# A change to a kernel

A Trainium2 kernel in raw Bass. Each change is traced through the code before it is run; then its result is given, and at the end why.

## The inputs

From the reference program:

~~~python
D_MODEL = 1024
BATCH = 1
SEQ = 256
DEPTH = 2
HEAD_DIM = 64
N_HEADS_A = D_MODEL // (2 * HEAD_DIM)
N_HEADS_B = D_MODEL // (2 * HEAD_DIM)
N_HEADS_C = D_MODEL // (2 * HEAD_DIM)
A_WIDTH = N_HEADS_A * HEAD_DIM
B_WIDTH = N_HEADS_B * HEAD_DIM
HYB_IN = 3 * A_WIDTH + 3 * B_WIDTH + N_HEADS_B
DIFF_QK = 2 * N_HEADS_C * HEAD_DIM
DIFF_V = N_HEADS_C * 2 * HEAD_DIM
D_FF = 2816
CONV_WIDTH = 3
ROPE_THETA = 10000.0
DILATED_PATTERNS = ((128, 1), (512, 4), (2048, 16))
BLOCK_Q = 128
NORM_EPS = 1e-6
SUBLN_EPS = 1e-5
N_EVEN = (DEPTH + 1) // 2
N_ODD = DEPTH // 2
CHUNK = 64
Q_BLOCK = 128
EPS = 1e-6
A_HEADS = 8
A_NOPE = 64
A_ROPE = 32
A_VDIM = 64
A_QLORA = 256
A_KVLORA = 128
B_HEADS = 4
B_DIM = 64
POOL_WINDOWS = (2, 4, 8, 16)
POOL_CH = 64
A_WIDTH_2 = A_HEADS * A_VDIM
B_WIDTH_2 = B_HEADS * B_DIM
C_WIDTH = len(POOL_WINDOWS) * POOL_CH
D_MIX = A_WIDTH_2 + B_WIDTH_2 + C_WIDTH
A_IN = A_QLORA + A_KVLORA + A_ROPE
B_IN = 3 * B_WIDTH_2
D_IN = A_IN + B_IN + C_WIDTH
def setup_inputs(seed=0):
    out = dict(first_inputs(seed))
    for name, value in second_inputs(seed + 1).items():
        if name != "x":
            out[name + "_2"] = value
    return out
def setup_inputs(seed=0):
    import zlib
    import numpy as np
    out = dict(_drawn_inputs(seed))
    spreads = {}
    factors = {'q_norm_g_2': 5.3,
     'kv_norm_g_2': 3.049,
     'final_g_2': 21.821,
     'pool_scale_2': 2.824,
     'b_group_2': 15.222}
    for name, (base, spread) in spreads.items():
        noise = np.random.default_rng([zlib.crc32(name.encode()), seed]).standard_normal(out[name].shape)
        drawn = base * np.exp(spread * noise) if base else spread * noise
        out[name] = __import__('jax').numpy.asarray(drawn.astype(out[name].dtype))
    for name, factor in factors.items():
        out[name] = (out[name] * factor).astype(out[name].dtype)
    return out
~~~

## The kernel

This version passes the check below. Parts that the changes do not touch are left out, as marked.

~~~python
import math
import numpy as np
import concourse.bass as bass
from concourse import mybir
from contextlib import ExitStack
F32 = mybir.dt.float32
F32R = mybir.dt.float32r
ALU = mybir.AluOpType
ACT = mybir.ActivationFunctionType
AX = mybir.AxisListType
P = 128
S = 256
NT = S // P
D = 1024
KT = D // P
HD = 64
# ... lines 17 to 26 left out
AHEAD = 2
NEG = -1e30
EPS = 1e-6
# ... lines 30 to 32 left out
MLA_SCALE = float(MLA_QK) ** -0.5
# ... lines 34 to 87 left out
SMALL, SMALL_N = _columns([
# ... lines 89 to 103 left out
HALVES = {False: [(0, 0), (0, 1), (1, 0), (1, 1)], True: [(0, 0), (1, 0), (0, 1), (1, 1)]}
# ... lines 105 to 109 left out
def build(nc, x, stream, router, small, const, fgain, out):
    es = ExitStack()
    with es:
        def sb(name, shape, dt=F32):
            return es.enter_context(nc.sbuf_tensor(name, shape, dt))
        def sem(name):
# ... lines 116 to 159 left out
        dT = rope_b[0:HD, :, :].rearrange("p t d -> p (t d)").rearrange("p (g s) -> p g s", g=4)
# ... lines 161 to 163 left out
        sml = sb("small_sb", [P, SMALL_N])
# ... lines 165 to 169 left out
        msq = sb("msq", [P, 16])
        cssq = sb("c_ssq", [P, 4])
        crs = sb("c_rstd", [P, 4])
        hss = sb("head_ssq", [P, 16])
        hrs = sb("head_rstd", [P, 16])
        gain_sub = sb("gain_sub", [P, 1])
        gained_ssq = sb("gained_ssq", [P, NT, 2])
        both_rstd = sb("both_rstd", [P, NT])
# ... lines 178 to 183 stand in the diff
        f_w = [s[:, i * S:(i + 1) * S] for s, i in ((spare_c, 1), (spare_c, 2), (spare_s, 0), (spare_s, 1),
                                                    (spare_c, 0), (spare_s, 2))]
        rope_flat, stick_flat = (a[:, :, :].rearrange("p t d -> p (t d)") for a in (rope_a, sT))
# ... lines 187 to 223 left out
        route_i = sb("route_integers", [P, 32], mybir.dt.int32)
        zero = sb("zero", [P, P], F32R)
        B = [es.enter_context(nc.psum_tensor(f"bank{i}", [P, 512], F32)) for i in range(8)]
# ... lines 227 to 233 stand in the diff
        pool_step = sem("pool_step")
        t_done, t_high, t_low = map(sem, ("t_done", "t_high_ready", "t_low_ready"))
        h_ready, bank_done = sem("h_ready"), sem("bank_done")
        dve_step, act_step = sem("dve_step"), sem("act_step")
        qk_tok_ready, qk_tr, qkT_ready, v_ready = map(sem, ("qk_tok_ready", "qk_transposed", "qkT_ready", "v_ready"))
        rows_done, fmask_ready = sem("forget_rows_done"), sem("forget_mask_ready")
        f_z, f_neg, f_ln, negc_ready = map(sem, ("forget_z_ready", "forget_neg_ready", "forget_ln_ready", "neg_c_ready"))
        s_done, nm_ready, p_ready, p_tr, pT_ready, pv_done, o_done = map(sem, (
            "scores_done", "neg_max_ready", "probs_ready", "probs_transposed", "probsT_ready", "pv_done", "o_done"))
        hss_ready, hrs_ready, lam_sum, lam_exp = map(sem, ("head_ssq_ready", "head_rstd_ready", "lam_sum", "lam_exp"))
        row_done, row_ready, gate_ready = map(sem, ("rstd_row_done", "rstd_row_ready", "gate_ready"))
        conv_init, conv_ready, silu_ready, hid_ready, g_high, g_low = map(sem, (
            "conv_init", "conv_ready", "silu_ready", "hid_ready", "hid_high_ready", "hid_low_ready"))
        m_silu, m_hid, m_tr, m_turned = map(sem, (
            "expert_silu_ready", "expert_hid_ready", "expert_hid_transposed", "expert_hid_turned"))
        zero_ready = sem("zero_ready")
        slot_in = [[sem(f"expert_part_in{i}_{half}") for half in range(2)] for i in range(SLOTS)]
        part_used = sem("expert_part_used")
        lanes_ready, place_done, pick_ready, turner_ready, spread_done, spread_ready, comb_ready, route_ready = map(sem, (
            "lanes_ready", "places_done", "pick_ready", "turner_ready", "spread_done", "spread_ready", "combine_ready",
            "route_ready"))
        tok_high_ready, tok_low_ready, gx_done, x_even, x_odd = map(sem, (
            "tok_high_ready", "tok_low_ready", "slots_gathered", "slots_even_ready", "slots_odd_ready"))
        ys_half_done, ys_high_ready, ys_ready, sc_done = map(sem, (
            "result_half_done", "result_high_ready", "result_ready", "scatter_done"))
        over_turn = [sem(f"overflow_turn{l}") for l in range(LAYERS)]
        over_in = [sem(f"overflow_chunk_in{l}") for l in range(LAYERS)]
        c_ssq_ready, c_rstd_ready, c_tok_ready, mla_group, mla_q_copied = map(sem, (
            "c_ssq_ready", "c_rstd_ready", "c_tok_ready", "mla_group_done", "mla_q_copied"))
        z_done, na_ready, nexp_ready, ln_ready, sp_ready, cum_done, d_ready, a_ready, spv_done = map(sem, (
            "stick_z_done", "stick_na_ready", "stick_exp_ready", "stick_ln_ready", "stick_sp_ready", "stick_cum_done",
            "stick_d_ready", "stick_a_ready", "stick_pv_done"))
        pool_d, pool_dT, pool_y = map(sem, ("pool_d_done", "pool_dT_ready", "pool_y_done"))
        router_in, router_high, router_low = map(sem, ("router_in", "router_high_ready", "router_low_ready"))
        r_products, r_bias = sem("router_products_done"), sem("router_bias_done")
        r_sub, r_exp, r_dif, r_exp2 = map(sem, (
            "router_sub_ready", "router_exp_ready", "router_dif_ready", "router_exp2_ready"))
        block = es.enter_context(nc.Block())
        def cs(name, a=0, b=None):
            lo, hi = CONST[name]
            return con[:, lo + a:hi if b is None else lo + b]
        def ps(name, a=0, b=None):
            lo, hi = SMALL[name]
            return sml[:, lo + a:hi if b is None else lo + b]
        ident = cs("ident")
        @block.sync
        def _(sync):
# ... lines 281 to 291 stand in the diff
            sync.dma_start(con[:, CONST_HEAD:], const[:, CONST_HEAD:]).then_inc(const_in, 16)
            sync.dma_start(fg[:, :], fgain[0]).then_inc(fg_in, 16)
            sync.dma_start(both_gain[:, :], fgain[0][0:1, :].rearrange("a (k p) -> p (a k)", p=P),
                           allow_slow_non_contiguous=True).then_inc(gain_in, 16)
# ... lines 296 to 304 left out
            def load_part(l, i):
# ... lines 306 to 316 left out
                elif at == 12:
                    sync.wait_ge(ssq_ready, 4 * (7 + 2 * l))
# ... lines 319 to 343 left out
        def _(pool):
            step = [0]
            def link(ins):
                step[0] += 1
                ins.then_inc(pool_step, 1)
                pool.wait_ge(pool_step, step[0])
            pool.wait_ge(head_in, 16)
            norm = [0]
            def rms(by_half=False, final=False, latent=False):
                order = HALVES[by_half]
                norm[0] += 1
                for t in range(NT):
                    pool.wait_ge(ssq_ready, 4 * norm[0] - 3 + order.index((t, 1)))
                    link(nc.gpsimd.tensor_scalar(msq[:, t:t + 1], ssq[:, t, 0:1], ssq[:, t, 1:2], EPS, ALU.add, ALU.add))
                    nc.gpsimd.tensor_tensor(rstd[:, t:t + 1], msq[:, t:t + 1], cs("minus_half", 0, 1), ALU.pow)\
# ... lines 359 to 378 stand in the diff
            pool.wait_ge(const_in, 16)
            for j in range(8):
                pool.wait_ge(hss_ready, j + 1)
                cols = slice(2 * j, 2 * j + 2)
                link(nc.gpsimd.tensor_scalar(msq[:, cols], hss[:, cols], 1.0 / P, SUB_EPS, ALU.mult, ALU.add))
                nc.gpsimd.tensor_tensor(hrs[:, cols], msq[:, cols], cs("minus_half", 0, 2), ALU.pow).then_inc(hrs_ready, 1)
            rms(True)
            rms(False, True)
            for l in range(LAYERS):
                if l:
                    pool.wait_ge(part_used, last_part(14) + 1)
                pool.dma_start(router_raw, router[l]).then_inc(router_in, 16)
                if l:
# ... lines 392 to 401 stand in the diff
                    for e in range(NE):
                        pool.wait_ge(over_turn[l], 3 + 12 * e if e else 1)
# ... lines 404 to 407 left out
        def _(act):
            step = [0]
            norm = [0]
            def link(ins):
                step[0] += 1
                ins.then_inc(act_step, 1)
                act.wait_ge(act_step, step[0])
            def split(c, off=0):
                u = c % RING
                if S_LAYER[1] <= c < S_LAYER[1] + RING:
                    act.wait_ge(part_used, last_part(RING + u) + 1)
                if c >= RING or not isinstance(off, int):
                    act.wait_ge(chunk_used, off * RING + (c - RING + 1))
                n = WIDTH.get(c, CH) // 2
                for half in range(2):
                    cols = slice(half * n, half * n + n)
                    act.wait_ge(half_in[u][half], (off + c // RING) * 16 + 16)
                    nc.scalar.activation(wh[:, u, cols], raw[:, u, cols], ACT.Copy).then_inc(w_high, 1)
            def rms(additions, by_half=False, pieces=range(4)):
                for i, (t, half) in enumerate(HALVES[by_half]):
# ... lines 428 to 434 left out
                    nc.scalar.activation(tok[:, t, cols], h[:, t, cols], ACT.Square, scale=float(D) ** -0.5,
                                         accum_out=ssq[:, t, half:half + 1]).then_inc(ssq_ready, 1)
            def squares_of_gained():
                for i, (t, half) in enumerate(HALVES[False]):
                    act.wait_ge(gained_ready, i + 1)
                    cols = slice(half * 512, half * 512 + 512)
                    nc.scalar.activation(tok[:, t, cols], v[:, t, cols], ACT.Square, scale=float(D) ** -0.5,
                                         accum_out=gained_ssq[:, t, half:half + 1]).then_inc(ssq_ready, 1)
# ... lines 443 to 458 left out
            def copy_v(c, banks, at, factor=None, norm=None):
                act.wait_ge(chunk_used, c + 1)
                if factor is not None:
                    act.wait_ge(rstd_ready, 2 * norm + 2)
                for t in range(NT):
                    scale = 1.0 if factor is None else factor[:, t:t + 1]
                    nc.scalar.activation(v[:, t, at:at + 512], B[banks + t][:, :], ACT.Copy, scale=scale).then_inc(v_ready, 1)
# ... lines 466 to 498 left out
            def plain(c0, n):
                for c in range(c0, c0 + n):
                    split(c + AHEAD)
# ... lines 502 to 539 left out
            def moe(l):
# ... lines 541 to 593 left out
                    act.wait_ge(turn_is, 3 + 12 * NE)
                if l + 1 < LAYERS:
                    split(S_LAYER[l + 1])
# ... lines 597 to 606 stand in the diff
            act.wait_ge(f_neg, 1)
            link(nc.scalar.activation(f_w[2], f_w[1], ACT.Exp))
            nc.scalar.activation(f_w[3], f_w[2], ACT.Ln, bias=1.0).then_inc(f_ln, 1)
# ... lines 610 to 612 left out
            plain(C_HYB_OUT, 3)
# ... lines 614 to 621 left out
            split(C_FFN[0] - 1 + AHEAD)
# ... lines 623 to 635 left out
            plain(C_DIFF_OUT, 3)
            ffn_high(1)
            split(C_FFN[1] - 1 + AHEAD)
            glu(1)
            for l in range(LAYERS):
                c0 = S_LAYER[l]
                factor, norm = ((both_rstd, 5), (rstd, 7))[l]
                if l == 0:
                    raw_high(t_layer(0, 0), 4, lambda k: both_gain[:, k:k + 1], c0 - 1)
                    plain(c0, 1)
                    squares_of_gained()
                    plain(c0 + 1, 1)
                else:
                    high(t_layer(l, 0), xh, lambda k: ps("norm1_g", l * KT + k, l * KT + k + 1), c0)
                    rms(5 + 2 * l)
                    plain(c0, 2)
                act.wait_ge(chunk_used, c0 + 2)
                for t in range(NT):
                    for j, (a, b) in enumerate(((0, 256), (256, 384))):
                        ins = nc.scalar.activation(c_tok[:, t, a:b], B[t][:, a:b], ACT.Square,
                                                   accum_out=cssq[:, 2 * t + j:2 * t + j + 1])
                ins.then_inc(c_ssq_ready, 1)
# ... lines 658 to 667 left out
                def mla_plain(i, at, with_v):
# ... lines 669 to 671 left out
                    for t in range(NT):
                        src = B[first + t][:, 0:512 if with_v else 384].rearrange("p (a d) -> p a d", a=4)
                        if with_v:
                            nc.scalar.activation(v[:, t, 256 * (i % 2):256 * (i % 2) + 256].rearrange("p (a d) -> p a d", a=4),
                                                 src[:, :, HD:2 * HD], ACT.Copy).then_inc(v_ready, 1)
                        nc.scalar.activation(mla_tok[i % 2][:, t, :].rearrange("p (a d) -> p a d", a=4)[:, :, 0:HD],
                                             src[:, :, 0:HD], ACT.Copy).then_inc(mla_q_copied, 1)
# ... lines 679 to 713 left out
                act.wait_ge(rstd_ready, 2 * (6 + 2 * l) + 2)
# ... lines 715 to 721 left out
        def _(dve):
            step = [0]
            tt, ts, stt = nc.vector.tensor_tensor, nc.vector.tensor_scalar, nc.vector.scalar_tensor_tensor
            def link(ins):
                step[0] += 1
                ins.then_inc(dve_step, 1)
                dve.wait_ge(dve_step, step[0])
            def split(c, off=0, halves=range(2)):
                u = c % RING
                if S_LAYER[1] <= c < S_LAYER[1] + RING:
                    dve.wait_ge(part_used, last_part(2 * RING + u) + 1)
                n = WIDTH.get(c, CH) // 2
                for half in halves:
                    cols = slice(half * n, half * n + n)
                    dve.wait_ge(w_high, off * (2 * RING) + (2 * c + half + 1))
                    tt(wl[:, u, cols], raw[:, u, cols], wh[:, u, cols].bitcast(F32), ALU.subtract).then_inc(w_low, 1)
            def plain(c0, n):
                for c in range(c0, c0 + n):
                    split(c + AHEAD)
            def normed(n):
                dve.wait_ge(rstd_ready, 2 * n + 1)
                ts(tok[:, 0, :], h[:, 0, :], rstd[:, 0:1], None, ALU.mult).then_inc(tok_ready, 1)
                dve.wait_ge(rstd_ready, 2 * n + 2)
                for half in range(2):
                    cols = slice(half * 512, half * 512 + 512)
                    ts(tok[:, 1, cols], h[:, 1, cols], rstd[:, 1:2], None, ALU.mult).then_inc(tok_ready, 1)
# ... lines 748 to 755 left out
            def rope(n, c, banks, cos, sin, norm=None):
# ... lines 757 to 761 left out
                if norm is not None:
                    dve.wait_ge(rstd_ready, 2 * norm + 2)
                for t in range(NT):
# ... lines 765 to 774 left out
                    tt(qk_tok[:, t, :], rope_a[:, t, :], rope_b[:, t, :], ALU.add).then_inc(qk_tok_ready, 1)
# ... lines 776 to 785 left out
            def attention(first, n, masks, scale, dv, diff, between=None, score_bank=0, turned_bank=6):
# ... lines 787 to 795 left out
                def probs(a):
# ... lines 797 to 801 left out
                    nc.vector.tensor_copy(prT[:, a % 2, :], B[turned_bank + a % 2][:, 0:384]).then_inc(pT_ready, 1)
                    if diff and a % 2:
                        dve.wait_ge(dve_step, step[0])
                        step[0] += 1
                        ts(rden[:, a, :], rden[:, a, :], lamb[:, 6:7], None, ALU.mult).then_inc(dve_step, 1)
# ... lines 807 to 825 left out
                def rest():
                    probs(0)
                    for a in range(n):
# ... lines 829 to 833 left out
                        if between is not None:
                            between(a)
                    dve.wait_ge(o_done, first + n)
                return start, rest
            def head_norms(a):
                if a % 2 and a >= 3:
                    j = (a - 3) // 2
                    dve.wait_ge(hrs_ready, j + 1)
                    for t in range(NT):
                        o = tok[:, t, j * P:(j + 1) * P]
                        ins = ts(o, o, hrs[:, 2 * j + t:2 * j + t + 1], None, ALU.mult)
# ... lines 845 to 847 left out
            def add_bank(t, half, c, by_rstd=False):
                if c is None:
# ... lines 850 to 854 left out
                if by_rstd:
                    stt(h[:, t, cols], B[2 * half + t][:, :], rstd[:, t:t + 1], h[:, t, cols], ALU.mult, ALU.add).then_inc(h_ready, 1)
                else:
                    tt(h[:, t, cols], h[:, t, cols], B[2 * half + t][:, :], ALU.add).then_inc(h_ready, 1)
            def out_projection(c0, between=None):
                split(c0 + AHEAD)
                split(c0 + 1 + AHEAD)
                for half in range(2):
                    add_bank(0, half, None)
                    add_bank(1, half, c0 + 2 * half + 1)
                    if half == 0:
                        between()
            def glu(l):
# ... lines 868 to 872 left out
                def tile(f, fi, u, buf):
                    w0 = sml[:, bass.ds(f + cw, 1)]
                    w1 = sml[:, bass.ds(f + (cw + FT), 1)]
                    dve.wait_ge(conv_init, fi + 1)
                    stt(conv[:, u, 1:S], gate_in[:, u, 0:S - 1], w1, conv[:, u, 1:S], ALU.mult, ALU.add)\
                        .then_inc(conv_ready, 1)
                    dve.wait_ge(conv_ready, fi * 2 + 1)
                    stt(conv[:, u, 2:S], gate_in[:, u, 0:S - 2], w0, conv[:, u, 2:S], ALU.mult, ALU.add)\
                        .then_inc(conv_ready, 1)
                    dve.wait_ge(silu_ready, fi + 1)
                    tt(hid[:, u, :], gate[:, u, :], B[4 + u][:, S:2 * S], ALU.mult).then_inc(hid_ready, 1)
# ... lines 884 to 898 stand in the diff
                        split(c + AHEAD, i * 2)
                        for u in range(2):
                            gate_times(u, c + u, i * 2)
                            if u == 0:
                                split(c + 1 + AHEAD, i * 2)
                            tile(i * 4 + (2 + 2 * j + u), i * 4 + (f0 + 2 + 2 * j + u), u, (1 + j) % 2)
                        split(c + 2 + AHEAD, i * 2)
                dve.wait_ge(rstd_ready, 4 * l + 4)
                for t, half in ((0, 0), (0, 1), (1, 0)):
                    add_bank(t, half, None, True)
            def raw_low(q, last, gain):
                split(last + AHEAD, 0, (0,))
                low(q, xl, xh, gain, range(0, 4))
                add_bank(1, 1, last, True)
                split(last + AHEAD, 0, (1,))
                low(q, xl, xh, gain, range(4, 8))
            def route(l):
                A3 = lambda j, n: rw[:, j, 0:NT * n].rearrange("p (t e) -> p t e", t=NT)
                col = lambda j: rw[:, j, 0:NT]
                wide = lambda j, n: col(j).unsqueeze(2).broadcast_to([P, NT, n])
# ... lines 919 to 921 left out
                each = lambda j, n: group(j).unsqueeze(2).broadcast_to([P, NT * NG, n])
# ... lines 923 to 929 left out
                nc.vector.tensor_copy(turner[:, :, 0:P], ident.unsqueeze(1).broadcast_to([P, NT, P]))
# ... lines 931 to 934 left out
                link(nc.vector.tensor_reduce(rl, B[0][:, 0:2 * NT * n].rearrange("p (t x n) -> p t n x", t=NT, x=2), AX.X, ALU.add))
                dve.wait_ge(rstd_ready, 2 * (6 + 2 * l) + 2)
                for t in range(NT):
                    ins = stt(rl[:, t, :], rl[:, t, :], rstd[:, t:t + 1], bias_rows, ALU.mult, ALU.add)
# ... lines 939 to 942 left out
                each_log = lambda j: A3(j, NG).unsqueeze(3).broadcast_to([P, NT, NG, EG])
# ... lines 944 to 969 left out
                nc.vector.tensor_reduce(col(12), A3(11, NG), AX.X, ALU.add).then_inc(r_dif, 1)
# ... lines 971 to 987 left out
            def picks(g):
                for t in range(NT):
                    lo = t * LANES + 4 * g
                    tt(pick[:, g % 2, t, :].rearrange("p (e j) -> p e j", e=4),
                       cs("slot", 1, CAP + 1).unsqueeze(1).broadcast_to([P, 4, CAP]),
                       pos[:, lo:lo + 4].unsqueeze(2).broadcast_to([P, 4, CAP]), ALU.is_equal).then_inc(pick_ready, 1)
            def moe(l):
# ... lines 995 to 1008 left out
                def add():
# ... lines 1010 to 1021 left out
                link(ts(f[:, 0:LANES], B[3][:, 0:LANES], float(CAP), None, ALU.is_gt))
                link(nc.vector.tensor_reduce(rw[:, 0, 0:1], f[:, 0:LANES], AX.X, ALU.max))
                lane_experts = lambda a: a.rearrange("p (j x) -> p j x", x=2)
                stt(lane_experts(share_over), pos.unsqueeze(2).broadcast_to([P, NT * LANES, 2]), float(CAP),
# ... lines 1026 to 1042 left out
                add()
                dve.wait_ge(route_ready, l + 1)
                overflow = dve.value_load(route_i[0:1, 0:1], min_val=0, max_val=1)
                with dve.If(overflow):
                    turn_is = over_turn[l]
                    nc.vector.engine_nop().then_inc(turn_is, 1)
# ... lines 1049 to 1054 left out
                    for half in range(2):
                        for t in range(NT):
                            cols = slice(half * 512, half * 512 + 512)
                            ins = tt(h[:, t, cols], h[:, t, cols], B[4 + 2 * half + t][:, :], ALU.add)
                    ins.then_inc(turn_is, 1)
                    dve.wait_ge(turn_is, 4 + 12 * NE)
                nc.vector.engine_nop().then_inc(h_ready, 4)
            def gained(n, ready):
                dve.wait_ge(fg_in, 16 * ready)
                for t in range(NT):
                    dve.wait_ge(rstd_ready, 2 * n + t + 1)
                    stt(h[:, t, :], h[:, t, :], rstd[:, t:t + 1], fg[:, :], ALU.mult, ALU.mult).then_inc(h_ready, 2)
            nc.vector.memset(zero[:, :].bitcast(F32), 0.0).then_inc(zero_ready, 1)
            nc.vector.memset(runs[:, :], 1.0)
            for t in range(NT):
                dve.wait_ge(x_in[t], 16)
# ... lines 1071 to 1080 stand in the diff
                                                    ALU.mult, ALU.add, lamb[:, j:j + 1]))
            ts(gain_sub[:, :], ps("subln"), 1.0 - LAM_INIT, None, ALU.mult).then_inc(lam_sum, 1)
            for at, n in ((0, NT * NE), (NT * NE, NT * NG)):
# ... lines 1084 to 1088 left out
            link(ts(f_w[4], f_w[0], -1.0, 0.0, ALU.mult, ALU.max))
            dve.wait_ge(f_ln, 1)
            dve.wait_ge(f_neg, 1)
            link(tt(f_w[5], f_w[4], f_w[3], ALU.add))
            link(nc.vector.memset(f_w[2], 1.0))
            nc.vector.tensor_tensor_scan(f_w[4], f_w[2], f_w[5], 0.0, ALU.mult, ALU.add)\
                .then_inc(negc_ready, 1)
            def forget_masks(first):
                for i in range(first, first + 4):
# ... lines 1098 to 1100 left out
                    tt(forget_mask[i][:, 0:P], rows[:, 0:P], cs("causal", 0, P), ALU.add)
                    tt(forget_mask[i][:, P:384], rows, cs("causal", P, 384), ALU.add).then_inc(fmask_ready, 1)
            def projections(c0, qk_first, kinds, start, between=None):
                for g in range(6):
                    c = c0 + 2 * g
                    split(c + AHEAD)
                    if g == 5:
                        start()
                    split(c + 1 + AHEAD)
                    if between is not None and g in (2, 3):
                        between(4 * (g - 2))
                    if g < 4:
                        kinds(g, qk_first + g, c + 1, 2 * (g % 2))
            def kinds0(g, n, c, banks):
                if g < 2:
                    rope(n, c, banks, *(("cos_q", "sin_q"), ("cos_k", "sin_k"))[g])
                else:
                    scaled(n, c, banks, [(0, 512, HD ** -0.5 if g == 2 else 1.0)])
            def kinds1(g, n, c, banks):
                rope(n, c, banks, *(("cos_q", "sin_q"), ("cos_k", "sin_k"))[g % 2], 2)
            start, rest = attention(0, 16, lambda a: cs("dilated") if a < 8 else forget_mask[a - 8], 1.0, HD, False)
            projections(C_HYB, 0, kinds0, start, forget_masks)
            dve.wait_ge(fmask_ready, 8)
            rest()
            nc.vector.engine_nop().then_inc(tok_ready, 2)
            low(T_L0O, xl, xh, one)
            def ffn_low(l, c0):
                gain = lambda k: ps("ffn_g", l * KT + k, l * KT + k + 1)
                q = (T_F0, T_F1)[l]
                def between():
                    split(c0 + 2 + AHEAD)
                    low(q, ffn_xl, ffn_xh, gain, range(0, 4))
                out_projection(c0, between)
                low(q, ffn_xl, ffn_xh, gain, range(4, 8))
            ffn_low(0, C_HYB_OUT)
            split(C_FFN[0] - 1 + AHEAD)
            glu(0)
            raw_low(T_L1, C_DIFF - 1, lambda k: ps("attn_g", KT + k, KT + k + 1))
            dve.wait_ge(gain_in, 16)
# ... lines 1140 to 1142 left out
            link(ts(lamb[:, 6:7], lamb[:, 5:6], -LAM_INIT, None, ALU.add))
            start, rest = attention(16, 16, lambda a: cs("causal"), 1.0, P, True, head_norms)
            projections(C_DIFF, 4, kinds1, start)
            rest()
# ... lines 1147 to 1149 left out
            split(C_FFN[1] - 1 + AHEAD)
            glu(1)
            def gained_parts(t):
                for half in range(2):
                    cols = slice(half * 512, half * 512 + 512)
                    tt(v[:, t, cols], h[:, t, cols], fg[:, cols], ALU.mult).then_inc(gained_ready, 1)
            for l in range(LAYERS):
                c0 = S_LAYER[l]
                n = 8 + 5 * l
                factor = (both_rstd, rstd)[l]
                if l == 0:
# ... lines 1161 to 1164 left out
                    plain(c0, 1)
                    gained_parts(1)
                    dve.wait_ge(rstd_ready, 10)
# ... lines 1168 to 1182 stand in the diff
                    ts(c_tok[:, t, 256:384], B[t][:, 256:384], crs[:, 2 * t + 1:2 * t + 2], None, ALU.mult)
                    kr = B[t][:, 384:416]
                    by = factor[:, t:t + 1]
                    stt(rope_a[:, t, 0:32], kr, by, cs("cos_m", 32 * t, 32 * t + 32), ALU.mult, ALU.mult)
# ... lines 1187 to 1192 stand in the diff
                    for i in range(first, first + 2):
                        dve.wait_ge(z_done, 4 * l + i + 1)
                        link(tt(zm[:, i, :], B[4 + i % 2][:, 0:384], cs("strict"), ALU.add))
                        stt(sw[:, i, :], zm[:, i, :], -1.0, zm[:, i, :], ALU.mult, ALU.min).then_inc(na_ready, 1)
                def mla_rotated(i):
                    first = MLA_BANKS[i]
                    for t in range(NT):
# ... lines 1200 to 1203 left out
                        co = cs("cos_m", 32 * t, 32 * t + 32).unsqueeze(1).broadcast_to([P, 4, 32])
                        si = cs("sin_m", 32 * t, 32 * t + 32).unsqueeze(1).broadcast_to([P, 4, 32])
# ... lines 1206 to 1208 left out
                        tt(mla_tok[i][:, t, :].rearrange("p (a d) -> p a d", a=4)[:, :, 64:96], a, b, ALU.add)\
                            .then_inc(qk_tok_ready, 1)
                def mla_shared(i):
                    for t in range(NT):
                        dve.wait_ge(mla_q_copied, 8 * l + 4 + 2 * i + t + 1)
                        nc.vector.tensor_copy(mla_tok[i][:, t, :].rearrange("p (a d) -> p a d", a=4)[:, :, 64:96],
                                              kr_tok[:, t, :].unsqueeze(1).broadcast_to([P, 4, 32]))\
# ... lines 1216 to 1220 left out
                split(c0 + 4 + AHEAD)
                split(c0 + 5 + AHEAD)
# ... lines 1223 to 1226 left out
                for i in range(4):
                    dve.wait_ge(ln_ready, 4 * l + i + 1)
                    stt(sw[:, i, :], zm[:, i, :], 0.0, sw[:, i, :], ALU.max, ALU.add).then_inc(sp_ready, 1)
# ... lines 1230 to 1233 left out
                def other_outputs(a):
                    if a == 6:
                        dve.wait_ge(pool_y, l + 1)
                        scale = ps("pool_scale", l * 256, l * 256 + 256).unsqueeze(1).broadcast_to([P, NT, 256])
# ... lines 1238 to 1240 left out
                start, rest = attention(32 + 8 * l, 8, lambda a: cs("chunked"), MLA_SCALE, HD, False, other_outputs, 2, 0)
                start()
                rest()
                nc.vector.engine_nop().then_inc(tok_ready, 2)
# ... lines 1245 to 1255 left out
        def _(pe):
# ... lines 1257 to 1311 left out
            def raw_transposes(q, additions, t, half, by_half=False):
                pe.wait_ge(h_ready, 4 * (additions - 1) + HALVES[by_half].index((t, half)) + 1)
# ... lines 1314 to 1323 left out
            def transposes(q, src, need, nk=KT, sem=None):
                pe.wait_ge(tok_ready if sem is None else sem, need)
# ... lines 1326 to 1342 left out
            def forget_rows(first):
# ... lines 1344 to 1347 left out
                for i in range(first, first + 4):
                    row = ident[0:8, i:i + 1].broadcast_to([8, P])
# ... lines 1350 to 1352 left out
            def projections(c0, n0, q, start, between=None, behind_first=None):
                for g in range(6):
# ... lines 1355 to 1361 left out
                    for j in group(c0 + 2 * g, 2, [B[b][:, :], B[b + 1][:, :]], 512, q if g == 0 else None, None,
# ... lines 1363 to 1365 left out
                        if j == 0 and g in (2, 3) and between is not None:
                            between(4 * (g - 2))
                        if j == 0 and g == 5:
# ... lines 1369 to 1375 stand in the diff
                    o = B[score_bank + a % 2]
                    q, k = operands(a)
                    for lo, hi, t in ((0, 128, 0), (128, 384, 1)):
                        ins = mm(o[:, lo:hi], q[:, t * P:(t + 1) * P], k[:, 0:hi - lo], start=True, stop=True)
                    ins.then_inc(s_done, 1)
                def turn(a):
                    pe.wait_ge(p_ready, first + a + 1)
                    if a >= 2:
                        pe.wait_ge(pT_ready, first + a - 1)
                    for j in range(3):
# ... lines 1386 to 1391 stand in the diff
                    busy(z, in_head, 256)
                    pe.wait_ge(pT_ready, first + a + 1)
                    pt = prT[:, a % 2, :]
                    mm(z[:, 0:dv], pt[:, 0:P], v_of(a, 0), start=True, stop=True)
                    mm(z[:, dv:2 * dv], pt[:, P:2 * P], v_of(a, 0), start=True, stop=False)
                    mm(z[:, dv:2 * dv], pt[:, 2 * P:3 * P], v_of(a, 1), start=False, stop=True).then_inc(pv_done, 1)
                def start():
                    scores(0)
                    scores(1)
                def rest():
                    turn(0)
                    for a in range(n):
                        if a + 2 < n:
                            scores(a + 2)
                        if between is not None:
                            between(a)
                        if a + 1 < n:
                            turn(a + 1)
                        values(a)
                    pe.wait_ge(nm_ready, first + n)
                    busy(B[score_bank], behind)
                return start, rest
# ... lines 1414 to 1435 left out
            def glu(l):
# ... lines 1437 to 1442 left out
                def first_up(c, q, additions):
# ... lines 1444 to 1455 left out
                    pe.wait_ge(rstd_ready, 4 * l + 4)
# ... lines 1457 to 1487 left out
            def moe(l):
# ... lines 1489 to 1587 left out
                mm(total, cs("ones"), chosen[1], start=False, stop=True, skip_group_check=True).then_inc(place_done, 1)
# ... lines 1589 to 1654 left out
            normed_transposes(T_L0)
            low_half(C_FB, 1)
            narrow(wh[:, C_FB, :], wl[:, C_FB, :], 8, B[2], T_L0).then_inc(chunk_used, 1)
# ... lines 1658 to 1666 stand in the diff
            def ffn_turned(q, c0, first, additions):
                def first_half():
                    for t in range(NT):
                        raw_transposes(q, additions, t, 0, True)
                out_projection(c0, first, first_half)
                raw_transposes(q, additions, 0, 1, True)
# ... lines 1673 to 1681 stand in the diff
            glu(1)
            for l in range(LAYERS):
                c0 = S_LAYER[l]
# ... lines 1685 to 1701 left out
                def stick_scores(first):
                    for i in range(first, first + 2):
# ... lines 1704 to 1706 left out
                        r = (i % 2) * HD
                        q, k = sT[r:r + HD, i // 2, :], sT[r:r + HD, 2 + i // 2, :]
                        mm(b[:, 0:S], k[:, 0:P], q, start=True, stop=True)
                        mm(b[:, S:384], k[:, P:S], q[:, P:S], start=True, stop=True).then_inc(z_done, 1)
                def stick_sums(first):
                    for i in range(first, first + 2):
# ... lines 1713 to 1716 left out
                        mm(o[:, 0:S], cs("upper"), sw[:, i, 0:S], start=True, stop=False, skip_group_check=True)
                        mm(o[:, P:S], cs("ones"), sw[:, i, S:384], start=False, stop=True, skip_group_check=True)
                        mm(o[:, S:384], cs("upper"), sw[:, i, S:384], start=True, stop=True, skip_group_check=True)\
# ... lines 1720 to 1744 left out
                pe.wait_ge(v_ready, vr + 2)
# ... lines 1746 to 1786 left out
                start, rest = attention(32 + 8 * l, 8, latent_heads, lambda a, t: v[:, t, a * HD:(a + 1) * HD], HD,
# ... lines 1788 to 1790 left out
                pe.wait_ge(v_ready, vr + 6)
# ... lines 1792 to 1872 left out
    put("inv_c", np.tile(np.array([1 / 256, 1 / 128] * 2, f), (P, 1)))
# ... lines 1874 to 1905 left out
        c0 = C_LAYER[l]
# ... lines 1907 to 1921 left out
def _small(a):
    small = np.zeros((P, SMALL_N), np.float32)
# ... lines 1924 to 1959 left out
~~~

## The check

Each version is built for the chip and then run in the instruction-level simulator with its race detector on. The run must end, and the outputs must be finite and agree with the reference within bounds. A version can fail by a data race, a semaphore race, a deadlock, NaN or inf, wrong values, a read of memory that it has not written, or a refusal by the build. The simulator fills memory that was never written with NaN and refuses most reads of bytes that still belong to an earlier tile. The race detector takes semaphore waits and drains, with what follows from them, as order. Queue order serves between TensorE's matmuls and transposes, except in the row-tile case below; on another engine it does not order a compute instruction's write after an earlier compute instruction's read, whatever the distance. It also counts as data races, when nothing orders them, two engines on one PSUM bank and 32-partition quadrant, reads included; two matmuls from different row tiles of one tiling mode into one bank and quadrant; and two Pool instructions in which different Q7 cores both read or both write the same 16 partitions, the cores being counted from each operand's start partition. A wait on an engine's compute instruction covers its earlier compute instructions. Most reads of SBUF or PSUM bytes last written under another tensor's name are refused, padding included.

## Change 1, to the kernel above

~~~diff
--- before.py
+++ after.py
@@ -178,6 +178,8 @@
         eps_msq = sb("eps_msq", [P, NT])
         eps_latent = sb("eps_latent", [P, 2 * NT])
         both_gain = sb("both_gain", [P, KT])
+        gained_msq = sb("gained_msq", [P, NT])
+        c_msq = sb("c_msq", [P, 2 * NT])
         lamb = sb("lam", [P, 8])
         lamw = rope_a[:, 0, 0:HD]
         spare_c, spare_s = (a[0:8, :, :].rearrange("p t d -> p (t d)") for a in (c_tok, sm))
@@ -227,7 +229,9 @@
         x_in = [sem(f"x_in{t}") for t in range(NT)]
         head_in, const_in, small_in, fg_in, out_done = map(sem, (
             "const_head_in", "const_in", "small_in", "fg_in", "out_done"))
-        gain_in, gained_ready = map(sem, ("gain_columns_in", "gained_ready"))
+        gain_in, gained_ready, gained_sum, c_sum_ready = map(sem, (
+            "gain_columns_in", "gained_ready", "gained_sum_ready", "c_sum_ready"))
+        eps_ready, eps_msq_ready = map(sem, ("eps_latent_ready", "eps_msq_ready"))
         half_in = [[sem(f"chunk_in{i}_{part}") for part in range(2)] for i in range(RING)]
         w_high, w_low, chunk_used = map(sem, ("w_high_ready", "w_low_ready", "chunk_used"))
         ssq_ready, rstd_ready, tok_ready = map(sem, ("ssq_ready", "rstd_ready", "tok_ready"))
@@ -281,11 +285,13 @@
             for t in range(NT):
                 sync.dma_start(h[:, t, :], x[t * P:(t + 1) * P, :]).then_inc(x_in[t], 16)
             sync.dma_start(con[:, 0:CONST_HEAD], const[:, 0:CONST_HEAD]).then_inc(head_in, 16)
+            sync.dma_start(sml[:, 0:2 * KT], small[:, 0:2 * KT]).then_inc(small_in, 16)
             n = WIDTH[C_FB] // 2
             for part in range(2):
                 sync.dma_start(raw[:, C_FB, part * n:part * n + n], stream[C_FB][:, part * n:part * n + n]).then_inc(half_in[C_FB][part], 16)
-            sync.dma_start(sml[:, :], small).then_inc(small_in, 16)
             for c in range(1, RING):
+                if c == 2:
+                    sync.dma_start(sml[:, 2 * KT:], small[:, 2 * KT:]).then_inc(small_in, 16)
                 for part in range(2):
                     cols = slice(part * CH // 2, (part + 1) * CH // 2)
                     sync.dma_start(raw[:, c, cols], stream[c][:, cols]).then_inc(half_in[c][part], 16)
@@ -359,20 +365,17 @@
                         .then_inc(rstd_ready, 1)
                     if final:
                         link(nc.gpsimd.tensor_scalar(eps_msq[:, t:t + 1], msq[:, t:t + 1], EPS, 0.0, ALU.mult, ALU.add))
+                        nc.gpsimd.engine_nop().then_inc(eps_msq_ready, 1)
                     if latent:
                         latent_eps(t, msq[:, t:t + 1])
             def latent_eps(t, mean):
                 link(nc.gpsimd.tensor_scalar(eps_latent[:, 2 * t:2 * t + 2], mean.broadcast_to([P, 2]), EPS, 0.0,
                                              ALU.mult, ALU.add))
+                nc.gpsimd.engine_nop().then_inc(eps_ready, 1)
             def rms_of_gained():
                 norm[0] += 1
-                for t in range(NT):
-                    pool.wait_ge(ssq_ready, 4 * norm[0] - 3 + HALVES[False].index((t, 1)))
-                    link(nc.gpsimd.tensor_scalar(msq[:, t:t + 1], gained_ssq[:, t, 0:1], gained_ssq[:, t, 1:2], 0.0, ALU.add, ALU.add))
-                    link(nc.gpsimd.tensor_tensor(msq[:, 8 + t:9 + t], msq[:, t:t + 1], eps_msq[:, t:t + 1], ALU.add))
-                    nc.gpsimd.tensor_tensor(both_rstd[:, t:t + 1], msq[:, 8 + t:9 + t], cs("minus_half", 0, 1), ALU.pow)\
-                        .then_inc(rstd_ready, 1)
-                    latent_eps(t, msq[:, 8 + t:9 + t])
+                pool.wait_ge(gained_sum, 1)
+                nc.gpsimd.tensor_tensor(both_rstd[:, :], gained_msq[:, :], cs("minus_half", 0, NT), ALU.pow).then_inc(rstd_ready, NT)
             rms()
             rms(True)
             rms()
@@ -392,10 +395,8 @@
                     rms(False, False, True)
                 else:
                     rms_of_gained()
-                pool.wait_ge(c_ssq_ready, l + 1)
-                link(nc.gpsimd.tensor_tensor(msq[:, 0:4], cssq[:, :], cs("inv_c"), ALU.mult))
-                link(nc.gpsimd.tensor_tensor(msq[:, 4:8], msq[:, 0:4], eps_latent[:, :], ALU.add))
-                nc.gpsimd.tensor_tensor(crs[:, :], msq[:, 4:8], cs("minus_half", 0, 4), ALU.pow).then_inc(c_rstd_ready, 1)
+                pool.wait_ge(c_sum_ready, l + 1)
+                nc.gpsimd.tensor_tensor(crs[:, :], c_msq[:, :], cs("minus_half", 0, 4), ALU.pow).then_inc(c_rstd_ready, 1)
                 rms(True)
                 pool.wait_ge(route_ready, l + 1)
                 with pool.If(pool.value_load(route_i[0:1, 0:1], min_val=0, max_val=1)):
@@ -597,10 +598,11 @@
                     split(S_LAYER[l + 1] + 1)
             rms(0)
             split(C_FB)
+            split(1)
             act.wait_ge(small_in, 16)
             high(T_L0, xh, lambda k: ps("attn_g", k, k + 1), 0)
-            split(1)
             split(AHEAD)
+            act.wait_ge(small_in, 32)
             act.wait_ge(chunk_used, C_FB + 1)
             nc.scalar.activation(f_w[0], B[2][0:8, 0:S], ACT.Identity,
                                  bias=sml[0:8, SMALL["b_f"][0]:SMALL["b_f"][1]]).then_inc(f_z, 1)
@@ -884,15 +886,17 @@
                     dve.wait_ge(g_high, fi + 1)
                     tt(gl[:, buf, u, :], hid[:, u, :], gh[:, buf, u, :].bitcast(F32), ALU.subtract).then_inc(g_low, 1)
                 f0 = l * FT
-                plain(c0, 1)
+                split(c0 + AHEAD, 0, (0,))
                 dve.wait_ge(row_done, l + 1)
                 nc.vector.tensor_copy(rstd_row, B[6][:, 0:S]).then_inc(row_ready, 1)
                 dve.wait_ge(row_ready, l + 1)
                 gate_times(0, c0, 0)
-                split(c0 + 1 + AHEAD)
+                split(c0 + AHEAD, 0, (1,))
                 tile(0, f0, 0, 0)
                 gate_times(1, c0 + 1, 0)
+                split(c0 + 1 + AHEAD, 0, (0,))
                 tile(1, f0 + 1, 1, 0)
+                split(c0 + 1 + AHEAD, 0, (1,))
                 with dve.Fori(0, (NFB - 1) // 2) as i:
                     for j in range(2):
                         c = c0 + 2 + 3 * j
@@ -1071,10 +1075,12 @@
             normed(0)
             split(C_FB)
             dve.wait_ge(head_in, 16)
+            split(1, 0, (0,))
             dve.wait_ge(small_in, 16)
             low(T_L0, xl, xh, lambda k: ps("attn_g", k, k + 1))
-            split(1)
+            split(1, 0, (1,))
             split(AHEAD)
+            dve.wait_ge(small_in, 32)
             for j in range(2):
                 lo = SMALL["lam"][0] + 2 * j * HD
                 link(nc.vector.tensor_tensor_reduce(lamw[:, :], sml[:, lo:lo + HD], sml[:, lo + HD:lo + 2 * HD], 1.0, 0.0,
@@ -1168,15 +1174,27 @@
                     for t in range(NT):
                         dve.wait_ge(gained_ready, 2 * t + 2)
                         ts(h[:, t, :], v[:, t, :], rstd[:, t:t + 1], None, ALU.mult).then_inc(h_ready, 2)
-                    plain(c0 + 1, 3)
+                    dve.wait_ge(ssq_ready, 24)
+                    link(tt(gained_msq[:, :], gained_ssq[:, :, 0], gained_ssq[:, :, 1], ALU.add))
+                    dve.wait_ge(eps_msq_ready, NT)
+                    tt(gained_msq[:, :], gained_msq[:, :], eps_msq[:, :], ALU.add).then_inc(gained_sum, 1)
+                    plain(c0 + 1, 1)
+                    ts(eps_latent[:, :].rearrange("p (t j) -> p t j", t=NT),
+                       gained_msq[:, :].unsqueeze(2).broadcast_to([P, NT, 2]), EPS, None, ALU.mult)
                 else:
                     gain = lambda k: ps("norm1_g", l * KT + k, l * KT + k + 1)
                     split(c0)
                     low(t_layer(l, 0), xl, xh, gain, range(0, 4))
                     split(c0 + 1)
                     low(t_layer(l, 0), xl, xh, gain, range(4, 8))
-                    plain(c0, 4)
+                    plain(c0, 2)
                 dve.wait_ge(rstd_ready, 2 * (5, 7)[l] + 2)
+                if l:
+                    dve.wait_ge(eps_ready, NT)
+                dve.wait_ge(c_ssq_ready, l + 1)
+                link(tt(c_msq[:, :], cssq[:, :], cs("inv_c"), ALU.mult))
+                tt(c_msq[:, :], c_msq[:, :], eps_latent[:, :], ALU.add).then_inc(c_sum_ready, 1)
+                plain(c0 + 2, 1)
                 dve.wait_ge(c_rstd_ready, l + 1)
                 for t in range(NT):
                     ts(c_tok[:, t, 0:256], B[t][:, 0:256], crs[:, 2 * t:2 * t + 1], None, ALU.mult)
@@ -1187,6 +1205,7 @@
                     stt(rope_b[:, t, 0:16], kr[:, 16:32], by, cs("sin_m", 32 * t, 32 * t + 16), ALU.mult, ALU.mult)
                     link(stt(rope_b[:, t, 16:32], kr[:, 0:16], by, cs("sin_m", 32 * t + 16, 32 * t + 32), ALU.mult, ALU.mult))
                     tt(kr_tok[:, t, :], rope_a[:, t, 0:32], rope_b[:, t, 0:32], ALU.add).then_inc(c_tok_ready, 1)
+                plain(c0 + 3, 1)
                 scaled(n, c0 + 3, 2, [(0, 256, HD ** -0.5), (256, 512, 1.0)], factor)
                 low(t_layer(l, 1), cl, ch, lambda k: ps("c_g", l * 3 + k, l * 3 + k + 1))
                 def stick_masked(first):
@@ -1369,7 +1388,8 @@
                             pe.wait_ge(qkT_ready, 2 * (n0 + 4))
                             pe.wait_ge(v_ready, n0 + 2)
                             start()
-            def attention(first, n, operands, v_of, dv, between=None, score_bank=0, turned_bank=6, in_head=0, behind=0):
+            def attention(first, n, operands, v_of, dv, between=None, score_bank=0, turned_bank=6, in_head=0, behind=0,
+                          values_in=None):
                 def scores(a):
                     if a >= 2:
                         pe.wait_ge(nm_ready, first + a - 1)
@@ -1386,6 +1406,8 @@
                         ins = nc.tensor.transpose(B[turned_bank + a % 2][:, j * P:(j + 1) * P], pr[:, a % 2, j * P:(j + 1) * P], ident)
                     ins.then_inc(p_tr, 1)
                 def values(a):
+                    if values_in is not None and a % (n // 2) == 0:
+                        pe.wait_ge(v_ready, values_in + 2 * (a // (n // 2)))
                     if a >= 2:
                         pe.wait_ge(o_done, first + a - 1)
                     z = B[4 + a % 2]
@@ -1658,9 +1680,9 @@
             def head_rows(a):
                 r = (a % 2) * HD
                 return qT[r:r + HD, a // 2, :], kT[r:r + HD, a // 2, :]
-            start, rest = attention(0, 16, head_rows, lambda a, t: v[:, t, a * HD:(a + 1) * HD], HD, behind=3)
+            start, rest = attention(0, 16, head_rows, lambda a, t: v[:, t, a * HD:(a + 1) * HD], HD, in_head=1,
+                                    behind=3, values_in=2)
             projections(C_HYB, 0, None, start, forget_rows)
-            pe.wait_ge(v_ready, 4)
             rest()
             pe.wait_ge(const_in, 16)
             transposes(T_L0O, tok, tokens_ready())
@@ -1673,9 +1695,8 @@
             ffn_turned(T_F0, C_HYB_OUT, T_L0O, 1)
             glu(0)
             start, rest = attention(16, 16, head_rows, lambda a, t: v[:, t, (a // 2) * P:(a // 2 + 1) * P], P,
-                                    behind=10)
+                                    in_head=1, behind=10, values_in=6)
             projections(C_DIFF, 4, T_L1, start, None, lambda: second_half(T_L1, 2))
-            pe.wait_ge(v_ready, 8)
             rest()
             transposes(T_L1O, tok, tokens_ready())
             ffn_turned(T_F1, C_DIFF_OUT, T_L1O, 3)
~~~

### Trace

1. Diff, in order.
- Buffers: `gained_msq` [P,2] and `c_msq` [P,4] are added, 24 bytes per partition.
- Semaphores: `gained_sum`, `c_sum_ready`, `eps_ready` and `eps_msq_ready` are added.
- Sync: the load of `sml` splits into columns 0:2*KT (0:16) and 16:, both counting on `small_in`.
- Pool: NOP increments follow the eps writes. `rms_of_gained` and the latent-norm sums shrink to one `pow` each.
- ACT start: `split(1)` moves up, and a wait for `small_in` 32 is added.
- DVE: `glu` splits by halves. The start-up waits change in the same way as on ACT. The gained sum, `eps_latent` (l = 0) and `c_msq` move to DVE. `plain` calls are regrouped.
- PE: `attention` gains `values_in`; `in_head=1` is passed twice; two `v_ready` waits before `rest()` go.

2. Split load of `sml`. Sync issues `sync.dma_start(sml[:, 0:2 * KT], ...).then_inc(small_in, 16)`, then the two C_FB halves, then chunk 1's two halves, then `sync.dma_start(sml[:, 2 * KT:], ...).then_inc(small_in, 16)`. The printed lines put no wait between the two small loads. ACT and DVE each execute `wait_ge(small_in, 16)` and then read `ps("attn_g", k, k + 1)`.

Can 16 be reached without the first load having landed? The Trainium skill's DMA page says completion is not FIFO per issuing engine. It also says that a DMA's 16 is made of separate per-engine increments, and that with two DMAs in flight on one semaphore a lower threshold can pass before the earlier one has fully landed. By count alone, 9 increments from the first load plus 7 from the second meet the wait. So could all 16 of the second. Nothing makes the second load's issue depend on the consumers of the first: `c == 2` is a Python loop position, and Sync does not wait for ACT or DVE there.

The threshold of 32 is sound, since it needs both loads. By count alone, the threshold of 16 is ambiguous. The surrounding start-up code gives each load that is waited for separately its own semaphore: `x_in[t]`, `head_in` against `const_in`, and `half_in[u][part]`. By count alone this is a wait that different increments could meet, and the suspicion stands.

3. Does the attn_g gain lie in columns 0:16? The `SMALL` list is left out, so this cannot be settled. `ps("attn_g", KT + k, KT + k + 1)` shows two layers of 8 columns, which agrees with 2*KT.

4. Start-up order. ACT now runs split(0), split(1), high, split(2). DVE runs split(0), half 0 of 1, low, half 1 of 1, split(2). `w_high` thresholds 2c+half+1 are 1..6 in order, and `w_low` also counts in order. ACT's `chunk_used` wait applies only for c >= RING. No cycle appears.

5. Pool norms. The visible norms before the gained one number five, so `ssq_ready` 24 = 4*6 marks the sixth set. `gained_sum` is raised once and awaited once. `then_inc(rstd_ready, NT)` moves 10 to 12, which meets 2*5+2. `eps_msq_ready` reaches 2 in the single `final=True` call. `eps_ready` reaches 2 only in the l = 1 latent call, and DVE waits for it only `if l`. Each NOP follows a `link`, whose wait covers the write. The counts agree.

6. DVE gained sum. `link(tt(gained_msq...))` separates the two adds. The second add increments `gained_sum`, `plain(c0 + 1, 1)` follows, and then `ts(eps_latent..., gained_msq..., EPS, None, ALU.mult)` reads that result. Is the read after the write ordered? DVE does not wait for `gained_sum`, and `split` waits only for `w_high`, which ACT raises without needing the sum. The Trainium skill's Vector page says DRAIN does not make an adjacent read-after-write safe, while one intervening DVE op removed the stale read in its measurement. Here two large subtractions intervene. This is a secondary doubt with no semaphore behind it, and it is met long after start-up.

7. Latent sums. `link(tt(c_msq, cssq, inv_c))` waits on a DVE step issued after the `eps_latent` write, so it covers that write. For l = 1 the Pool writer of `eps_latent` is covered by `eps_ready`. Pool reads `c_msq` only after `c_sum_ready` l+1, and DVE's wait on `c_rstd_ready` in l = 0 protects the rewrite in l = 1. Pool's operands are all SBUF. `gained_ssq[:, :, 0]` is a legal [P,2] stride-2 view.

Can DVE stall on `c_ssq_ready`? ACT needs `chunk_used` c0+2, so chunks c0 and c0+1. DVE has already split as far as c0+3. No cycle.

8. `glu`. Halves of c0+2 and then c0+3 still come out in sequence. Row and gate work before them needs chunks c0 and c0+1, split earlier by `split(C_FFN[l] - 1 + AHEAD)` and its predecessor. The Fori's first split is c0+4. The printed lines show no new wait cycle, though PE's `glu` body is left out.

9. PE `values_in`. With n = 16 the wait falls at a = 0 and a = 8: 2 then 4, and for the second attention 6 then 8. `projections` waits for `v_ready` n0+2 before `start()`, so 2 and 6 denote the first half of `v`. HYB heads 0..7 use columns 0:512, and DIFF heads 0..7 use blocks 0..3, the same 512 columns. Columns 512: are first used at a = 8, after the larger count.

With `in_head=1`, busy work enters banks 4/5 before `pT_ready`. For a = 0 and 1 the preceding `turn` waits on `p_ready`, which follows DVE's `nm_ready` and so its earlier reads there. For a >= 2 `o_done` precedes. The body of `busy` is left out; no conflict shows.

10. Weighing. The first fault met is step 2: two unordered loads share `small_in` while ACT and DVE wait for 16. No printed line orders the second load after either wait. The ambiguous wait itself would be the primary form. Step 6 is later and weaker. The forecast is a semaphore race on `small_in`.

Verdict before the run: it fails with a semaphore race (chance of passing: 14 in 100).

### Result

The version failed with a data race.

~~~text
RaceCondition: Single-core race (core 0)
READ(gained_msq) without proper synchronization with prior op WRITE(gained_msq) which is DVE instruction #875, but this READ is only synchronized with DVE instructions through #874.
Prior Instruction I-4814 : DVE TensorTensor wait:S[eps_msq_ready]>=2 out=[dt.float32@gained_msq_set:[[2, 128], [1, 2]]] in=[dt.float32@gained_msq_set:[[2, 128], [1, 2]], dt.float32@eps_msq_set:[[2, 128], [1, 2]]] op=AluOpType.add  update:S[gained_sum_ready]++1
Current Instruction I-4819 : DVE TensorScalarPtr out=[dt.float32@eps_latent_set:[[4, 128], [1, 4]]] in=[dt.float32@gained_msq_set:[[2, 128], [1, 2], [0, 2]], 0.000001] op0=AluOpType.mult reverse0=False op1=AluOpType.bypass reverse1=False apply_transpose=False is_tensor_scalar_addr=False is_scalar_tensor_tensor=False is_tensor_tensor_scan=False negate_second_output=False 
~~~

## Trying a fix

Step 6 found it: I-4819, the `eps_latent` multiply, reads `gained_msq` from I-4814 (#875), while DVE is synchronized only through #874. It needs `gained_sum` 1 before the read. Step 2's shared `small_in` is mended too: Sync waits for 16 before the second load.

~~~diff
--- before.py
+++ after.py
@@ -292,4 +292,5 @@
             for c in range(1, RING):
                 if c == 2:
+                    sync.wait_ge(small_in, 16)
                     sync.dma_start(sml[:, 2 * KT:], small[:, 2 * KT:]).then_inc(small_in, 16)
                 for part in range(2):
@@ -1180,4 +1181,5 @@
                     tt(gained_msq[:, :], gained_msq[:, :], eps_msq[:, :], ALU.add).then_inc(gained_sum, 1)
                     plain(c0 + 1, 1)
+                    dve.wait_ge(gained_sum, 1)
                     ts(eps_latent[:, :].rearrange("p (t j) -> p t j", t=NT),
                        gained_msq[:, :].unsqueeze(2).broadcast_to([P, NT, 2]), EPS, None, ALU.mult)
~~~

The producer raises `gained_sum` to 1 in DVE's own queue, so the new wait orders the read and cannot block on a later instruction. Sync's wait needs only the first small load, issued earlier, so neither wait closes a cycle. No buffer, semaphore or count is added. The later `c_msq` reads already have a `link` between them. What remains is a hidden fault in the earlier `values` waits' removal or in left-out code around `busy`. Chance of passing: 77 in 100.

The patched version passed the check.

The run confirms both waits together; the patched version was not run on a chip. The DVE wait cures the reported race. The Sync wait also keeps the second small load's increments behind the first's full 16; no run reported a race there. It gives up the overlap of the first small load with the issue of the second and of chunk 2 onwards. No further place to mend shows in the printed lines.

## Why change 1 failed

The deciding rule is the check's: semaphore waits and drains, with what follows from them, give order, and between compute instructions queue order serves only for TensorE's matmuls and transposes, except in the row-tile case. Before the change Pool did this sum, and `link` waited for it before `latent_eps` read it.

For a chip it is unclear. The Trainium skill's Vector page says DRAIN does not make such a read safe, yet one intervening DVE op removed the stale read as measured, and two intervene here.

The trace in hindsight. Step 6 reached the exact pair, then step 10 ranked it "later and weaker". It leaned on "Here two large subtractions intervene", which concerns a chip measurement; the check counts waits and drains. "DVE does not wait for `gained_sum`" already decided it, on every schedule.

Step 10 forecast a semaphore race on `small_in`. The failing run went past the start-up waits to the gained sum and reported none there. The patched version orders the second load behind the first, so its pass says nothing about the unordered pair.

By the Trainium skill's DMA page two DMAs in flight on one semaphore can meet a threshold early, and 9 + 7 = 16 is sound arithmetic. "So could all 16 of the second" is not: each increment lands only after every earlier write from its SDMA engine, and both loads span 128 partitions and so use the same 16 engines. All 16 of the second would mean that the first had landed.

Step 7's claim that the later `link` covers the `eps_latent` write holds: a wait on an engine's compute instruction covers its earlier compute instructions.

To carry over. When a sum moves to DVE and DVE itself reads it back, look before the read for a drain or a DVE wait that covers the write. The wait may be on the writing instruction, on a later DVE compute instruction, or on another engine's work that itself follows the write. For this check an increment that DVE never waits for, directly or through another engine, is not order, and neither is work in between.
